# A change to a kernel

A Trainium2 kernel in raw Bass. Each change is traced through the code before it is run; then its result is given, and at the end why.

## The inputs

From the reference program:

~~~python
D_MODEL = 1024
BATCH = 1
SEQ = 512
DEPTH = 2
M_HEADS = 4
M_HEAD_DIM = 256
M_WIDTH = M_HEADS * M_HEAD_DIM
M_CHUNK = 128
CONV_WIDTH = 5
ATT_SLOTS = 8
ATT_HEAD_DIM = 64
ATT_PATTERNS = ((128, 1), (512, 4), (2048, 16))
N_PATTERNS = 3
ATT_HEADS = ATT_SLOTS * N_PATTERNS
ATT_WIDTH = ATT_HEADS * ATT_HEAD_DIM
ATT_OUT = ATT_SLOTS * ATT_HEAD_DIM
D_FF = -(-8 * D_MODEL // (3 * 256)) * 256
DN_ALPHA = (2 * DEPTH) ** 0.25
DN_BETA = (8 * DEPTH) ** -0.25
LN_EPS = 1e-5
NEG = -1e30
IN_SECTIONS = (2 * M_WIDTH, M_WIDTH, M_WIDTH, 4 * M_HEADS, 3 * ATT_WIDTH, 2 * D_MODEL)
N_IN = sum(IN_SECTIONS)
HEAD_DIM = 64
EPS = 1e-6
LRU_WIDTH = D_MODEL // 2
LRU_BLOCKS = 8
LRU_BLOCK = LRU_WIDTH // LRU_BLOCKS
LRU_CONV = 4
LRU_C = 8.0
SB_HEADS = 8
SB_WIDTH = SB_HEADS * HEAD_DIM
Q_BLOCK = 128
N_EVEN_SPLITS = 5
SWA_HEADS = D_MODEL // HEAD_DIM
SWA_KV_HEADS = 4
SWA_GROUP = SWA_HEADS // SWA_KV_HEADS
WINDOW = 128
D_FF_2 = 2816
FFN_CONV = 3
N_EVEN = (DEPTH + 1) // 2
def setup_inputs(seed=0):
    out = dict(first_inputs(seed))
    for name, value in second_inputs(seed + 1).items():
        if name != "x":
            out[name + "_2"] = value
    return out
def setup_inputs(seed=0):
    import zlib
    import numpy as np
    out = dict(_drawn_inputs(seed))
    spreads = {}
    factors = {'conv_w': 5.983,
     'conv_b': 64.0,
     'gn_w': 8.0,
     'b_ada': 5.513,
     'norm_mix_g_2': 8.0,
     'norm_ffn_g_2': 7.621,
     'ev_conv_b_2': 4.595,
     'ev_ba_2': 8.0,
     'ev_bx_2': 8.0,
     'ev_qn_g_2': 8.0,
     'ev_kn_g_2': 21.799,
     'od_qn_g_2': 24.319,
     'od_kn_g_2': 28.196,
     'od_sinks_2': 64.0,
     'ffn_conv_b_2': 8.0}
    for name, (base, spread) in spreads.items():
        noise = np.random.default_rng([zlib.crc32(name.encode()), seed]).standard_normal(out[name].shape)
        drawn = base * np.exp(spread * noise) if base else spread * noise
        out[name] = __import__('jax').numpy.asarray(drawn.astype(out[name].dtype))
    for name, factor in factors.items():
        out[name] = (out[name] * factor).astype(out[name].dtype)
    return out
~~~

## The kernel

This version passes the check below. Parts that the changes do not touch are left out, as marked.

~~~python
from collections import deque
from contextlib import ExitStack
import numpy as np
import concourse.bass as bass
from concourse import mybir
from concourse.alu_op_type import AluOpType as ALU
F32 = mybir.dt.float32
F32R = mybir.dt.float32r
ACT = mybir.ActivationFunctionType
AX = mybir.AxisListType
S = 512
D = 1024
NT = D // 128
FF = 2816
FT = FF // 128
ALPHA = float(4 ** 0.25)
LN_EPS = 1e-5
RMS_EPS = 1e-6
NEG = -1e30
SLOPES = [float(np.float32(2.0) ** np.float32(-8.0 * h / 24)) for h in range(1, 25)]
OFF = [0, 512, 896, 1152, 1280]
NRAW, NSPLIT, AHEAD = 5, 4, 3
CH = 1024
KB = 1024
BASE = 16512
ARENA = BASE + 112 * KB + 256
C_ID, C_ONE, C_TRI, C_ND1, C_ND2, C_GI, C_COL = 0, 128, 256, 384, 512, 640, 672
C_SEL = 680
NCONST = C_SEL + 512
def shape_constants():
# ... lines 31 to 49 left out
    for b in range(4):
        key = 128 * b - 64 + w
        dist = np.abs(p + 64 - w)
        ok = (dist <= 64) & (key >= 0) & (key < S)
        nd0[:, 256 * b:256 * b + 256] = np.where(ok, -1.0 * dist, -1e33)
# ... lines 55 to 69 stand in the diff
    return plan, at
class Null:
    shape = ()
    def __getitem__(self, _):
        return self
    def rearrange(self, *_, **__):
        return self
    def bitcast(self, _):
        return self
    def unsqueeze(self, _):
        return self
    def to_broadcast(self, _):
        return self
class Queues:
# ... lines 84 to 87 left out
    def wait(self, eng, *tokens):
        need = {}
        stack = list(tokens)
        while stack:
            t = stack.pop()
            if t is None:
                continue
            if isinstance(t, list):
                stack += t
            else:
                need[t[0]] = max(need.get(t[0], 0), t[1])
        for s, v in need.items():
            if self.seen[eng].get(s, 0) < v:
                self.seen[eng][s] = v
                self.q[eng].append((s, v, None))
    def op(self, eng, fn, *tokens, sem=None, by=1):
        self.wait(eng, *tokens)
# ... lines 105 to 109 left out
    def now(self):
        return [(e, self.count[e]) for e in ("pe", "act", "dve", "pool") if self.count.get(e)]
class Ring:
    def __init__(self, tiles, tokens=()):
        self.free = deque((t, list(tokens)) for t in tiles)
    def get(self):
        t, w = self.free.popleft()
        return t, w
    def put(self, t, *tokens):
        self.free.append((t, list(tokens)))
def program(nc, A, out, order):
    dry = order is None
    Q = Queues()
# ... lines 123 to 127 left out
    def dma(fn, sem, *w):
        return Q.op("sp", fn, *w, sem=sem, by=16)
    def at(name, kb, shape, dt=F32, base=ARENA):
        if dry:
            return Null()
        n = names[name] = names.get(name, 0) + 1
        return nc.alloc_sbuf_tensor_at(f"{name}_{n}", list(shape), dt, offset=base + int(kb * KB))
    def ring(name, kb, n, width, dt=F32, tokens=(), base=ARENA):
        step = width * 4 / KB
        return Ring([at(f"{name}{i}", kb + i * step, [128, width], dt, base) for i in range(n)], tokens)
# ... lines 138 to 140 left out
    H = at("H", 52, [128, NT, S], F32, BASE)
    UH = at("UH", 68, [128, NT, S], F32R, BASE)
    UL = at("UL", 84, [128, NT, S], F32R, BASE)
    CO = at("CO", 100, [128, NCONST], F32, BASE)
    plan, nvec = vec_plan()
    ngrp = -(-nvec // 128)
# ... lines 147 to 149 left out
    AD = at("AD", cb, [128, 4, 48], F32, BASE)
    cb += 0.75
    SM = at("SM", cb, [128, 160], F32, BASE)
    cb += 0.625
    ST = at("ST", cb, [128, 3, 2, 4, 8], F32, BASE)
    cb += 0.75
    CL = at("CL", cb, [128, 4, 4, 4], F32, BASE)
    cb += 0.25
    EM = at("EM", cb, [128, 2, 4, 4], F32, BASE)
# ... lines 159 to 161 left out
    ident = CO[:, C_ID:C_ID + 128]
# ... lines 163 to 167 left out
    def vec(name, i, j, n=1):
        a = plan[(name, i)][0] + j
        return VT[:, a:a + n]
    PS = Ring([Null()] * 8 if dry else [nc.psum_tensor(f"ps{i}", [128, 512], F32).__enter__() for i in range(8)])
    def mm(o, l, r, start, stop, *w, inc=False, skip=False):
        return pe(lambda e: e.matmul(o, l, r, start=start, stop=stop, skip_group_check=skip), *w, inc=inc)
    def tr(o, i, idn, *w, inc=False):
        return pe(lambda e: e.transpose(o, i, idn), *w, inc=inc)
    def copy(eng, o, i, *w):
        if eng == "act":
            return act(lambda e: e.activation(o, i, ACT.Copy), *w)
        return Q.op(eng, lambda e: e.tensor_copy(o, i), *w)
    def af(o, i, f, *w, **k):
        return act(lambda e: e.activation(o, i, f, **k), *w)
    def tt(o, a, b, op, *w, eng="dve"):
        return Q.op(eng, lambda e: e.tensor_tensor(o, a, b, op), *w)
    def ts(o, a, s1, s2, op0, op1, *w, eng="dve"):
        if s2 is None:
            return Q.op(eng, lambda e: e.tensor_scalar(o, a, s1, None, op0), *w)
        return Q.op(eng, lambda e: e.tensor_scalar(o, a, s1, s2, op0, op1), *w)
    def stt(o, a, s, b, op0, op1, *w):
        return dve(lambda e: e.scalar_tensor_tensor(out=o, in0=a, scalar=s, in1=b, op0=op0, op1=op1), *w)
    def recip(o, i, *w):
        return dve(lambda e: e.reciprocal(o, i), *w)
# ... lines 192 to 198 left out
    def load(i):
        split, name, lay, k0, kn, c0, cw = order[i]
        slot = i % NRAW
        W = A[name][lay]
        src = W[k0 * 128:(k0 + kn) * 128, c0:c0 + cw].rearrange("(t p) n -> p t n", p=128)
        dst = raws[slot][:, 0:kn * cw].rearrange("p (t n) -> p t n", t=kn)
        tok = dma(lambda e: e.dma_start(dst, src), f"w{slot}", raw_free[slot])
# ... lines 206 to 213 left out
        raw, hi, lo = raws[c["slot"]], his[s], los[s]
        t1 = copy("act", hi[:, 0:n], raw[:, 0:n], c["tok"], sp_free[s])
        t2 = tt(lo[:, 0:n], raw[:, 0:n], hi[:, 0:n].bitcast(F32), ALU.subtract, t1, sp_free[s], eng="pool")
        raw_free[c["slot"]] = [t2]
        raw_done.add(i)
        c.update(hi=hi, lo=lo, s=s, w1=[t1], w2=[t2])
    st["nsplit"] = 0
    def pump(i):
        j = st["nsplit"]
        while True:
            while st["load"] < len(order) and (st["load"] < NRAW or (st["load"] - NRAW) in raw_done):
                load(st["load"])
                st["load"] += 1
            if j > min(i + AHEAD, len(order) - 1) or j >= st["load"]:
                break
            if order[j][0]:
                if sp_open[st["split"] % NSPLIT]:
                    break
                splitw(j)
            j += 1
        st["nsplit"] = j
    def weights(spec):
        i = st["get"]
        st["get"] += 1
        if dry:
            used.append(spec)
            return {"i": i, "hi": Null(), "lo": Null(), "raw": Null(), "w1": [], "w2": [], "tok": None}
        assert order[i] == spec
        pump(i)
        c = chunk[i]
        c["i"] = i
        if not spec[0]:
            c["raw"] = raws[c["slot"]]
        else:
            assert "hi" in c
        return c
    def weights_done(c, tok):
        if dry:
            return
        if "s" in c:
            sp_open[c["s"]] = False
            sp_free[c["s"]] = [tok]
        else:
            raw_free[c["slot"]] = [tok]
            raw_done.add(c["i"])
    def mm3(o, wh, wl, xh, xl, first, last, wtok, xtok):
# ... lines 260 to 281 stand in the diff
            c = weights((True, name, lay, k0, 2, c0, 512))
            for kt in range(2):
                k = k0 + kt
                for (cols, m), (bank, bw) in zip(blocks, banks):
                    o = bank[0:m, :]
                    wh, wl = (c[x][:, kt * 512:(kt + 1) * 512] for x in ("hi", "lo"))
# ... lines 288 to 293 left out
    def hilo(hi, lo, src, w, eng="dve"):
        t1 = copy("act", hi, src, w)
        t2 = tt(lo, src, hi.bitcast(F32), ALU.subtract, t1, w, eng=eng)
        return t1, t2
    CS = SM[:, 0:16]
    cs_tok = []
    def ada_units():
        free = []
# ... lines 302 to 308 stand in the diff
                        w, k = c["raw"][:, kt * 512:(kt + 1) * 512], CS[:, cc + k0 + kt:cc + k0 + kt + 1]
                        if k0 + kt == 0:
                            t = ts(ACC[:, :], w, k, None, ALU.mult, None, c["tok"], t)
                        else:
                            t = stt(ACC[:, :], w, k, ACC[:, :], ALU.mult, ALU.add, c["tok"], t)
                    weights_done(c, t)
                    yield
                bank, bw = PS.get()
# ... lines 317 to 323 stand in the diff
                    ad_done.add((blk, q // 4))
                yield
    ad_done = set()
# ... lines 327 to 329 left out
        for _ in range(n):
            if next(fill, 1) == 1:
                break
    def need_ada(blk, part):
        while (blk, part) not in ad_done:
            next(fill)
# ... lines 336 to 354 stand in the diff
            elif name in ("conv_w", "ffn_conv_w_2", "ev_conv_w_2"):
                src = A[name][i].rearrange("a (r p) -> (a r) p", p=128)
            else:
                src = A[name][i].rearrange("(r p) -> r p", p=128)
            r = 0
            while r < nr:
# ... lines 361 to 367 stand in the diff
        bg_tok = dma(lambda e, i=i: e.dma_start(BG[:, i:i + 1], A["b_gates"][i].rearrange("(a b) -> a b", b=1)), "c3")
# ... lines 369 to 384 stand in the diff
    skb_tok = copy("dve", SKB, bank[:, 0:16], tok)
    PS.put(bank, skb_tok)
    C8 = SM[:, 52:56]
    t = stt(C8, vec("ev_lam_2", 0, 0, 4), -1.0, vec("ev_lam_2", 0, 0, 4), ALU.mult, ALU.min, vt_tok)
    t = af(C8, C8, ACT.Exp, t)
    t = af(C8, C8, ACT.Ln, t, bias=1.0)
    LM = SM[:, 56:60]
    t1 = ts(LM, vec("ev_lam_2", 0, 0, 4), -1.0, 0.0, ALU.mult, ALU.max, vt_tok)
    t = tt(C8, C8, LM, ALU.add, t, t1)
    c8_tok = ts(C8, C8, 8.0, None, ALU.mult, None, t)
    QG = SM[:, 60:64]
# ... lines 396 to 422 stand in the diff
    def spread(cols, Dt, lhs, w):
        t = tt(Dt[:, :, :], ident.unsqueeze(1).to_broadcast([128, 4, 128]),
               cols.unsqueeze(2).to_broadcast([128, 4, 128]), ALU.mult, w)
        bank, bw = PS.get()
        tok = mm(bank[:, :], lhs, Dt[:, :, :].rearrange("p a b -> p (a b)"), True, True, t, bw, inc=True)
        return bank, tok
# ... lines 429 to 434 stand in the diff
        sq, R, w0 = norm_tiles()
        pm, tok = mean
        if mod:
            blk, jsc, jsh, part = mod
            ta = [need_ada(blk, p) for p in part]
            ta = ts(S1, ad(blk, jsc), 1.0, None, ALU.add, None, ta, w0)
            tb = tt(B1, S1, b, ALU.mult, ta)
            mt = tt(B1, B1, ad(blk, jsh), ALU.add, tb)
        gt = ts(GB, b, keep, None, ALU.mult, None, w0)
        vb, vw = PS.get()
        for kt in range(NT):
            t = stt(H[:, kt, :], pm[:, :], -1.0 / D, H[:, kt, :], ALU.mult, ALU.add, tok, htok[kt])
            htok[kt] = t
            s, sw = sq.get()
            t = af(s[:, :], H[:, kt, :], ACT.Square, t, sw)
            vt = total(vb, vw, s[:, :], kt, NT, t)
            sq.put(s, vt)
# ... lines 452 to 502 stand in the diff
        while tasks or live:
            if tasks:
                live.append(tasks.popleft())
            live = [g for g in live if next(g, live) is not live]
            step(len(tasks))
    def first_attention(lay, ut):
        w0 = Q.now()
# ... lines 510 to 549 left out
        def head(g, h):
# ... lines 551 to 554 left out
            W = 256 if g == 0 else 128
            V = VA[g % 2]
# ... lines 557 to 629 left out
        L = lins()
# ... lines 631 to 635 left out
        yt = []
        def tail():
            RR = at("RR", 70, [8, 3, 2, S])
            MI = at("MI", 82, [8, 2, S])
# ... lines 640 to 665 left out
            for j in range(4):
# ... lines 667 to 674 left out
                yt.append(list(hilo(YBH[:, j, :], YBL[:, j, :], NUM[:, 0, j, :], [t, w0])))
                yield
        return YBH, YBL, yt, tail()
    def first_mlstm(lay, ut, tail):
# ... lines 679 to 685 stand in the diff
        box = {}
        def gates():
            bank, tok = lin_tile("w_in", lay, 4096, NT, UH, UL, ut)
            t = af(Z16[0:16, :], bank[0:16, :], ACT.Identity, tok, bg_tok, w0, bias=BG[:, lay:lay + 1])
            PS.put(bank, t)
            for j in range(4):
                t1 = dma(lambda e, j=j: e.dma_start(G4[:, j, :], Z16[4 * j:4 * j + 4, :]), "c5", t, w0)
            box["g"] = t1
            yield
        def lins():
# ... lines 696 to 705 left out
            for h in range(4):
                made[h] = []
                for i, f0 in enumerate((2 * h, 2 * h + 1, 8 + 2 * h, 9 + 2 * h)):
# ... lines 709 to 717 left out
                    t = ts(q[:, :], pad[:, 0:512], vec("conv_w", lay, f0, 1), vec("conv_b", lay, f0, 1),
                           ALU.mult, ALU.add, t, qw)
                    for k in range(1, 5):
                        t = stt(q[:, :], pad[:, k:k + 512], vec("conv_w", lay, 16 * k + f0, 1), q[:, :],
                                ALU.mult, ALU.add, t)
# ... lines 723 to 764 stand in the diff
        PD = [at("PF", 32, [128, 1280]), at("PB", 37, [128, 1280])]
# ... lines 766 to 775 stand in the diff
        def head(h):
            while len(made.get(h, ())) < 4:
                next(L, None)
            qk = made[h]
# ... lines 780 to 788 stand in the diff
            pd_free = rel["PD"]
            for sb in range(4):
                bank, bw = PS.get()
# ... lines 792 to 794 left out
                for d in range(2):
                    c0, c1 = (sb * 128, 512) if d == 0 else (0, sb * 128 + 128)
# ... lines 797 to 853 left out
            for v in range(2):
                b0, t0 = nb[(0, v)]
                b1, t1 = nb[(1, v)]
                x, xw = xr_.get()
                ta = tt(HV[v][:, :], b0[:, :], NB[0][:, :], ALU.mult, t0, nt_, rel["HV"])
                tb_ = tt(x[:, :], b1[:, :], NB[1][:, :], ALU.mult, t1, nt_, xw)
                PS.put(b0, ta)
                PS.put(b1, tb_)
# ... lines 862 to 887 stand in the diff
                if h:
                    next(tasks[h - 1], None)
                if h < 4:
# ... lines 891 to 896 left out
    def first_block(lay, ut, htok):
        YBH, YBL, ybt, tail = first_attention(lay, ut)
        YA, yat = first_mlstm(lay, ut, tail)
        w0 = Q.now()
        YAH, YAL = at("YAH", 32, [128, NT, S], F32R), at("YAL", 48, [128, NT, S], F32R)
        SH, SL = at("SH", 16, [128, NT, S], F32R), at("SL", 64, [128, NT, S], F32R)
        sg = ring("sg", 80, 6, 512, tokens=w0)
        yt = []
# ... lines 905 to 913 left out
        w1 = Q.now()
        stk = []
        for m in range(NT):
# ... lines 917 to 928 left out
                r.append((s, t))
            t = tt(r[0][0][:, :], r[0][0][:, :], r[1][0][:, :], ALU.add, r[0][1], r[1][1])
            sg.put(r[1][0], t)
# ... lines 932 to 938 stand in the diff
        sg = ring("fg", 88, 3, 520, tokens=w0)
# ... lines 940 to 946 stand in the diff
                t = copy("act", s[:, 2:514], bank[:, :], tok, sw)
                PS.put(bank, t)
                x, xw = sg.get()
                t = ts(x[:, 0:512], s[:, 0:512], vec("ffn_conv_w_2", lay, m, 1), vec("ffn_conv_b_2", lay, m, 1),
                       ALU.mult, ALU.add, t, z, xw)
                for k in (1, 2):
                    t = stt(x[:, 0:512], s[:, k:k + 512], vec("ffn_conv_w_2", lay, 22 * k + m, 1), x[:, 0:512],
                            ALU.mult, ALU.add, t)
                sg.put(s, t)
                s = x
                t = af(s[:, 0:512], s[:, 0:512], ACT.Silu, t)
# ... lines 958 to 970 stand in the diff
        for t_, (x, xt) in enumerate(zip(tiles, toks)):
            s, sw = tmp.get()
            t = af(s[:, 0:512], x, ACT.Square, xt, sw)
            tok = mm(bank[0:8, :], CO[:, C_GI + 8 * t_:C_GI + 8 * t_ + 8], s[:, 0:512], t_ == 0, t_ == n - 1,
                     t, bw, inc=True)
# ... lines 976 to 989 left out
    def even_layer(ut, htok):
        w0 = Q.now()
        YH, YL = at("YH", 0, [128, NT, S], F32R), at("YL", 16, [128, NT, S], F32R)
        XR, GR = at("XR", 32, [128, 4, S]), at("GR", 40, [128, 4, S])
        QK = at("QK", 48, [128, 8, S])
        V = at("V", 64, [128, 4, 512])
        BD = at("BD", 72, [128, 2, 4, 128])
        RG = [at(f"RG{i}", 76 + 2 * i, [8, S]) for i in range(2)]
# ... lines 998 to 1000 left out
        for a, wn in enumerate(("ev_wa_2", "ev_wx_2")):
            for par in range(2):
                src = A[wn][0].rearrange("(t x) k j -> x k t j", x=2)[par]
                bd_tok = dma(lambda e, a=a, par=par, src=src: e.dma_start(
                    BD[64 * par:64 * par + 64, a, :, 64 * par:64 * par + 64], src), "c6", t)
        yt = [None] * 8
# ... lines 1007 to 1014 stand in the diff
                qt.append(t)
            G = lin_rows("ev_w_in_2", 0, 2048, [(slice(128 * b, 128 * b + 128), 128) for b in range(4)], UH, UL, ut)
            next(G)
# ... lines 1018 to 1029 left out
                bank, tok = lin_tile("ev_w_in_2", 0, 128 * i, NT, UH, UL, ut)
# ... lines 1031 to 1041 left out
                bank, tok = lin_tile("ev_w_in_2", 0, 512 + 128 * i, NT, UH, UL, ut)
# ... lines 1043 to 1075 left out
        L, R = lins(), lru()
        while next(L, L) is not L:
            next(R, None)
        for _ in R:
            pass
        nq, nk = nqk
        w1 = Q.now()
        zr = Ring([at(f"zs{i}", (32, 37, 42, 72)[i], [128, 1280]) for i in range(4)], w1)
        spr = Ring([at(f"sp{i}", 77 + 5 * i, [128, 1280]) for i in range(3)], w1)
        box = {}
# ... lines 1086 to 1136 left out
        for h in range(8):
            if h < 7:
                next(hs[h + 1])
            next(hs[h])
            if h < 6:
# ... lines 1142 to 1148 stand in the diff
        QT = at("QT", 32, [128, NT, S])
        KT_ = at("KT", 48, [128, 2, 640])
        V = at("OV", 53, [128, 4, 256])
# ... lines 1152 to 1154 left out
        pts = ring("op", 83, 2, 1024, tokens=w0)
        RG = at("ORG", 91, [8, S])
        tmp = ring("otmp", 93, 1, 512, tokens=w0)
# ... lines 1158 to 1166 stand in the diff
                kt.append([t, z])
            kn = head_norm([KT_[:, i, 128:640] for i in range(2)], kt, QG[:, 3:4], tmp, RG, 4, w0)
            next(kn)
            cs = [weights((True, "od_w_in_2", 0, 4 * i, 4, 1280, 256)) for i in range(2)]
# ... lines 1171 to 1196 left out
                    bank, tok = lin_tile("od_w_in_2", 0, 128 * i, NT, UH, UL, ut)
# ... lines 1198 to 1222 left out
        def head(h):
# ... lines 1224 to 1241 left out
            t = ts(mx, mx, SKB[:, h:h + 1], -1.0, ALU.max, ALU.mult, t, skb_tok)
            t0 = af(ex, mx, ACT.Exp, t, wm, bias=SKB[:, h:h + 1])
            for b in range(4):
# ... lines 1245 to 1251 stand in the diff
            for b in range(4):
# ... lines 1253 to 1258 stand in the diff
                bank, bw = PS.get()
                lo_ = 1 if half == 0 else 0
                for n in range(lo_, 4):
                    c0 = 512 * half + 128 * n
# ... lines 1263 to 1272 left out
            for b in range(4):
                for n in range(2):
                    if b == 0 and n == 0:
                        continue
                    last = mm(pv[po:po + 64, b * 128:(b + 1) * 128], V[:, b - 1 + n, kv * 64:(kv + 1) * 64],
                              p[:, 256 * b + 128 * n:256 * b + 128 * n + 128], n == 0 or b == 0, n == 1,
                              et, vt, pw, inc=b == 3 and n == 1)
            pts.put(p, last)
            if x:
                u = hilo(YH[:, i, :], YL[:, i, :], pv[:, :], [last, w0])
                PS.put(pv, *u)
# ... lines 1284 to 1290 stand in the diff
    ta = ts(S1, ad(0, 1), 1.0, None, ALU.add, None, ta)
    ut, htok = [], []
    for kt in range(NT):
        bank, bw = PS.get()
        for b in range(4):
            tok = tr(bank[:, b * 128:(b + 1) * 128], X0[:, b, kt * 128:(kt + 1) * 128], ident, xn_tok, bw, inc=b == 3)
        s, sw = sq.get()
        t1 = ts(s[:, :], bank[:, :], S1[:, kt:kt + 1], ad(0, 0, kt, 1), ALU.mult, ALU.add, tok, ta, sw)
# ... lines 1299 to 1304 left out
    for lay in range(2):
        mean = first_block(lay, ut, htok)
        ut = norm_ln(htok, mean, vec("ln1_g", lay, 0, 8), vec("ln1_b", lay, 0, 8), ALPHA, (lay, 4, 3, (1, 2)))
        mean = ffn(lay, ut, htok, lay, False)
# ... lines 1309 to 1320 stand in the diff
        tt_ = []
        for half in range(2):
            bank, bw = PS.get()
            for i in range(4):
                kt = 4 * half + i
                tok = tr(bank[:, i * 128:(i + 1) * 128], H[:, kt, b * 128:(b + 1) * 128], ident, htok[kt], bw,
                         inc=i == 3)
# ... lines 1328 to 1331 left out
    Q.wait("sp", done)
# ... lines 1333 to 1336 left out
def emit(nc, Q):
    with ExitStack() as ctx:
        sems = {s: ctx.enter_context(nc.semaphore(f"s_{s}")) for s in Q.count}
# ... lines 1340 to 1374 left out
    arrays, A = {}, {}
# ... lines 1376 to 1379 left out
        A[name] = nc.dram_tensor(f"in_{name}", a.shape, _mybir.dt.from_np(a.dtype), kind="ExternalInput").ap()
# ... lines 1381 to 1385 left out
~~~

## The check

Each version is built for the chip and then run in the instruction-level simulator with its race detector on. The run must end, and the outputs must be finite and agree with the reference within bounds. A version can fail by a data race, a semaphore race, a deadlock, NaN or inf, wrong values, a read of memory that it has not written, or a refusal by the build. The simulator fills memory that was never written with NaN and refuses most reads of bytes that still belong to an earlier tile. The race detector takes semaphore waits and drains, with what follows from them, as order. Queue order serves between TensorE's matmuls and transposes, except in the row-tile case below; on another engine it does not order a compute instruction's write after an earlier compute instruction's read, whatever the distance. It also counts as data races, when nothing orders them, two engines on one PSUM bank and 32-partition quadrant, reads included; two matmuls from different row tiles of one tiling mode into one bank and quadrant; and two Pool instructions in which different Q7 cores both read or both write the same 16 partitions, the cores being counted from each operand's start partition. A wait on an engine's compute instruction covers its earlier compute instructions. Most reads of SBUF or PSUM bytes last written under another tensor's name are refused, padding included.

## Change 1, to the kernel above

~~~diff
--- before.py
+++ after.py
@@ -55,15 +55,17 @@
         ok = (w > p) & (w <= p + 128) & ((w >= 128) | (b > 0))
         swa[:, 256 * b:256 * b + 256] = np.where(ok, 0.0, NEG)
     return c, nd0, swa
-VECS = [("b_ada", 48, 2), ("conv_w", 80, 2), ("conv_b", 16, 2), ("gn_w", 8, 2),
+VECS = [("c", 8, 1), ("c_2", 8, 1), ("b_ada", 48, 2), ("conv_w", 80, 2), ("conv_b", 16, 2), ("gn_w", 8, 2),
         ("ln1_g", 8, 2), ("ln1_b", 8, 2), ("ln2_g", 8, 2), ("ln2_b", 8, 2),
-        ("c", 8, 1), ("c_2", 8, 1), ("ada_b_2", 48, 2), ("norm_mix_g_2", 8, 2),
+        ("ada_b_2", 48, 2), ("norm_mix_g_2", 8, 2),
         ("norm_ffn_g_2", 8, 2), ("ev_conv_w_2", 16, 1), ("ev_conv_b_2", 4, 1), ("ev_ba_2", 4, 1),
         ("ev_bx_2", 4, 1), ("ev_lam_2", 4, 1), ("ffn_conv_w_2", 66, 2), ("ffn_conv_b_2", 22, 2),
         ("ev_qn_g_2", 1, 1), ("ev_kn_g_2", 1, 1), ("od_qn_g_2", 1, 1), ("od_kn_g_2", 1, 1)]
 def vec_plan():
     at, plan = 0, {}
     for name, rows, n in VECS:
+        if name == "conv_w":
+            at = 128
         for i in range(n):
             plan[(name, i)] = (at, rows)
             at += rows
@@ -260,22 +262,25 @@
         mm(o, wh, xh, first, False, wtok[0], xtok)
         mm(o, wh, xl, False, False)
         return mm(o, wl, xh, False, last, wtok[1], inc=last)
-    def lin_tile(name, lay, c0, KT, XH, XL, xtok):
+    def lin_tiles(tiles, KT, XH, XL, xtok):
         filler(1)
-        bank, bw = PS.get()
+        banks = [PS.get() for _ in tiles]
+        toks = [None] * len(tiles)
         for k0 in range(0, KT, 8):
             kn = min(8, KT - k0)
-            c = weights((True, name, lay, k0, kn, c0, 128))
-            Q.wait("pe", bw)
+            cs = [weights((True, name, lay, k0, kn, c0, 128)) for name, lay, c0 in tiles]
             for kt in range(kn):
                 k = k0 + kt
-                last = kt == kn - 1
-                mm(bank[:, :], c["hi"][:, kt * 128:(kt + 1) * 128], XH[:, k, :], k == 0, False, c["w1"], xtok[k])
-                mm(bank[:, :], c["hi"][:, kt * 128:(kt + 1) * 128], XL[:, k, :], False, False)
-                tok = mm(bank[:, :], c["lo"][:, kt * 128:(kt + 1) * 128], XH[:, k, :], False, k == KT - 1,
-                         c["w2"], inc=last)
-            weights_done(c, tok)
-        return bank, tok
+                for i, (c, (bank, bw)) in enumerate(zip(cs, banks)):
+                    wh, wl = (c[x][:, kt * 128:(kt + 1) * 128] for x in ("hi", "lo"))
+                    mm(bank[:, :], wh, XH[:, k, :], k == 0, False, c["w1"], xtok[k][0], bw)
+                    mm(bank[:, :], wl, XH[:, k, :], False, False, c["w2"])
+                    toks[i] = mm(bank[:, :], wh, XL[:, k, :], False, k == KT - 1, xtok[k][1], inc=kt == kn - 1)
+            for c, tok in zip(cs, toks):
+                weights_done(c, tok)
+        return [(bank, tok) for (bank, _), tok in zip(banks, toks)]
+    def lin_tile(name, lay, c0, KT, XH, XL, xtok):
+        return lin_tiles([(name, lay, c0)], KT, XH, XL, xtok)[0]
     def lin_rows(name, lay, c0, blocks, XH, XL, xtok):
         banks = [PS.get() for _ in blocks]
         for k0 in range(0, NT, 2):
@@ -302,7 +307,7 @@
         for blk, (wn, cc) in enumerate((("w_ada", 0), ("w_ada", 0), ("ada_w_2", 8), ("ada_w_2", 8))):
             bn = "b_ada" if blk < 2 else "ada_b_2"
             for q in range(12):
-                t = [vt_tok, cs_tok, free]
+                t = [vt0_tok, cs_tok, free]
                 for k0 in range(0, 8, 2):
                     c = weights((False, wn, blk % 2, k0, 2, 512 * q, 512))
                     for kt in range(2):
@@ -317,7 +322,8 @@
                 for m in range(4):
                     tok = mm(bank[:, m:m + 1], ACC[:, m * 128:(m + 1) * 128], onec, True, True, t, bw, inc=m == 3)
                 free = [tok]
-                t = tt(AD[:, blk, 4 * q:4 * q + 4], bank[:, 0:4], vec(bn, blk % 2, 4 * q, 4), ALU.add, tok, vt_tok)
+                t = tt(AD[:, blk, 4 * q:4 * q + 4], bank[:, 0:4], vec(bn, blk % 2, 4 * q, 4), ALU.add, tok,
+                       vt0_tok if blk < 2 else vt_tok)
                 PS.put(bank, t)
                 ad_tok[(blk, q // 4)] = t
                 if q % 4 == 3:
@@ -336,19 +342,24 @@
         return ad_tok[(blk, part)]
     def ad(blk, j, t=0, n=8):
         return AD[:, blk, 8 * j + t:8 * j + t + n]
-    c_tok = dma(lambda e: e.dma_start(CO[:, :], A["const"]), "c0")
     rows = at("rows", 0, [128, ngrp, 128])
     z_tok = pool(lambda e: e.memset(rows[:, :, :], 0.0))
     X0 = at("X0", 8, [128, 4, D])
-    x_tok = dma(lambda e: e.dma_start(X0[:, :, :], A["x"][0].rearrange("(b p) d -> p b d", p=128)), "c1")
-    v_tok = None
+    v_tok, v0_tok = None, None
     for name, nr, n in VECS:
+        if name == "conv_w":
+            v0_tok = v_tok
+            c_tok = dma(lambda e: e.dma_start(CO[:, :], A["const"]), "c0")
+            x_tok = dma(lambda e: e.dma_start(X0[:, :, :], A["x"][0].rearrange("(b p) d -> p b d", p=128)), "c1")
+            if not dry:
+                pump(-AHEAD - 1)
+        vs = "c2" if v0_tok else "c9"
         for i in range(n):
             a, _ = plan[(name, i)]
             if nr == 1:
                 for x in range(2):
                     v_tok = dma(lambda e, a=a, x=x, name=name: e.dma_start(
-                        rows[a % 128:a % 128 + 1, a // 128, 64 * x:64 * x + 64], A[name]), "c2", z_tok)
+                        rows[a % 128:a % 128 + 1, a // 128, 64 * x:64 * x + 64], A[name]), vs, z_tok)
                 continue
             if name in ("c", "c_2", "ev_ba_2", "ev_bx_2", "ev_lam_2"):
                 src = A[name].rearrange("a (r p) -> (a r) p", p=128)
@@ -361,7 +372,7 @@
                 g, q = divmod(a + r, 128)
                 m = min(nr - r, 128 - q)
                 v_tok = dma(lambda e, g=g, q=q, m=m, r=r, src=src: e.dma_start(
-                    rows[q:q + m, g, :], src[r:r + m, :]), "c2", z_tok)
+                    rows[q:q + m, g, :], src[r:r + m, :]), vs, z_tok)
                 r += m
     BG = SM[0:16, 16:18]
     for i in range(2):
@@ -369,16 +380,41 @@
     SK = SM[0:1, 20:36]
     sk_tok = dma(lambda e: e.dma_start(SK, A["od_sinks_2"]), "c3")
     vt_tok = []
-    for g0 in range(0, ngrp, 4):
+    S1, B1, GB = (SM[:, 64 + 8 * i:72 + 8 * i] for i in range(3))
+    EPS_LN, EPS_RMS, WARM = SM[:, 104:105], SM[:, 105:106], SM[:, 106:107]
+    DN = SM[:, 120:128]
+    def turn(g0, n, w):
         bank, bw = PS.get()
-        n = min(4, ngrp - g0)
         for g in range(n):
-            tok = tr(bank[:, g * 128:(g + 1) * 128], rows[:, g0 + g, :], ident, c_tok, v_tok, bw, inc=g == n - 1)
+            tok = tr(bank[:, g * 128:(g + 1) * 128], rows[:, g0 + g, :], ident, c_tok, w, bw, inc=g == n - 1)
         t = copy("dve", VT[:, g0 * 128:(g0 + n) * 128], bank[:, 0:n * 128], tok)
         PS.put(bank, t)
-        vt_tok.append(t)
+        return t
+    def first_norm():
+        ncol = SM[:, 128:136]
+        sqt = at("sqt", 24, [128, D])
+        lt = []
+        for b in range(4):
+            xb = X0[:, b, :]
+            m = ncol[:, b:b + 1]
+            t = dve(lambda e, m=m, xb=xb: e.tensor_reduce(m, xb, AX.X, ALU.add), x_tok)
+            t = ts(m, m, 1.0 / D, None, ALU.mult, None, t)
+            t = ts(xb, xb, m, None, ALU.subtract, None, t)
+            v = ncol[:, 4 + b:5 + b]
+            t = af(sqt[:, :], xb, ACT.Square, t, lt, accum_out=v)
+            lt = [t]
+            t = ts(v, v, 1.0 / D, LN_EPS, ALU.mult, ALU.add, t)
+            t = af(v, v, ACT.Sqrt, t)
+            t = recip(v, v, t)
+            t = ts(xb, xb, v, None, ALU.mult, None, t)
+        return t
+    vt0_tok = turn(0, 1, v0_tok)
     for i, cn in enumerate(("c", "c_2")):
-        cs_tok.append(af(CS[:, 8 * i:8 * i + 8], vec(cn, 0, 0, 8), ACT.Silu, vt_tok))
+        cs_tok.append(af(CS[:, 8 * i:8 * i + 8], vec(cn, 0, 0, 8), ACT.Silu, vt0_tok))
+    eps_tok = [dve(lambda e: e.memset(EPS_LN, LN_EPS)), dve(lambda e: e.memset(EPS_RMS, RMS_EPS))]
+    xn_tok = first_norm()
+    for g0 in range(1, ngrp, 4):
+        vt_tok.append(turn(g0, min(4, ngrp - g0), v_tok))
     SKB = SM[:, 36:52]
     bank, bw = PS.get()
     tok = mm(bank[:, 0:16], CO[0:1, C_ONE:C_ONE + 128], SK, True, True, sk_tok, c_tok, bw, inc=True)
@@ -396,27 +432,6 @@
     t = None
     for i, (vn, sc) in enumerate((("ev_qn_g_2", 0.125), ("ev_kn_g_2", 1.0), ("od_qn_g_2", 0.125), ("od_kn_g_2", 1.0))):
         qg_tok = ts(QG[:, i:i + 1], vec(vn, 0, 0, 1), sc, None, ALU.mult, None, vt_tok)
-    S1, B1, MC, RC, GB = (SM[:, 64 + 8 * i:72 + 8 * i] for i in range(5))
-    EPS_LN, EPS_RMS = SM[:, 104:105], SM[:, 105:106]
-    eps_tok = [dve(lambda e: e.memset(EPS_LN, LN_EPS)), dve(lambda e: e.memset(EPS_RMS, RMS_EPS))]
-    MM_, EX, DN = SM[:, 112:116], SM[:, 116:120], SM[:, 120:128]
-    ncol = SM[:, 128:136]
-    sqt = at("sqt", 24, [128, D])
-    lt = []
-    for b in range(4):
-        xb = X0[:, b, :]
-        m = ncol[:, b:b + 1]
-        t = dve(lambda e, m=m, xb=xb: e.tensor_reduce(m, xb, AX.X, ALU.add), x_tok)
-        t = ts(m, m, 1.0 / D, None, ALU.mult, None, t)
-        t = ts(xb, xb, m, None, ALU.subtract, None, t)
-        v = ncol[:, 4 + b:5 + b]
-        t = af(sqt[:, :], xb, ACT.Square, t, lt, accum_out=v)
-        lt = [t]
-        t = ts(v, v, 1.0 / D, LN_EPS, ALU.mult, ALU.add, t)
-        t = af(v, v, ACT.Sqrt, t)
-        t = recip(v, v, t)
-        t = ts(xb, xb, v, None, ALU.mult, None, t)
-    xn_tok = t
     def norm_tiles():
         w = Q.now()
         return ring("nrm", 88, 2, 512, tokens=w), at("nrd", 92, [128, S]), w
@@ -429,6 +444,10 @@
     def rstd(dst, src, scale, eps, w):
         t = af(dst, src, ACT.Sqrt, w, eps_tok, scale=scale, bias=eps)
         return recip(dst, dst, t)
+    def warm():
+        wt = box_sqrt.get("t")
+        box_sqrt["t"] = af(WARM, EPS_LN, ACT.Sqrt, eps_tok, wt)
+    box_sqrt = {}
     def total(bank, bw, x, i, n, *w):
         return mm(bank[:, :], ones, x, i == 0, i == n - 1, *w, bw, inc=True)
     def norm_ln(htok, mean, g, b, keep, mod):
@@ -452,51 +471,79 @@
         PS.put(pm, htok[-1])
         tok = rstd(R[:, :], vb[:, :], 1.0 / D, EPS_LN, [vt, w0])
         PS.put(vb, tok)
-        ut = []
+        if not mod:
+            warm()
+            sb, sbw = PS.get()
+            for kt in range(NT):
+                t = stt(H[:, kt, :], H[:, kt, :], g[:, kt:kt + 1], R[:, :], ALU.mult, ALU.mult, tok, htok[kt])
+                t = ts(H[:, kt, :], H[:, kt, :], keep, GB[:, kt:kt + 1], ALU.mult, ALU.add, t, gt)
+                htok[kt] = [t]
+                s, sw = sq.get()
+                t = af(s[:, :], H[:, kt, :], ACT.Square, t, sw)
+                vt = total(sb, sbw, s[:, :], kt, NT, t)
+                sq.put(s, vt)
+            return sb, vt
+        ut = split_tiles(sq, lambda kt, s, sw: ts(
+            s, H[:, kt, :], S1[:, kt:kt + 1], B1[:, kt:kt + 1], ALU.mult, ALU.add,
+            first(kt, stt(H[:, kt, :], H[:, kt, :], g[:, kt:kt + 1], R[:, :], ALU.mult, ALU.mult, tok, htok[kt])),
+            mt, sw))
         for kt in range(NT):
-            t = stt(H[:, kt, :], H[:, kt, :], g[:, kt:kt + 1], R[:, :], ALU.mult, ALU.mult, tok, htok[kt])
-            if mod:
+            htok[kt] = [af(H[:, kt, :], H[:, kt, :], ACT.Identity, ut[kt][0], gt, scale=keep, bias=GB[:, kt:kt + 1])]
+        return ut
+    def first(kt, tok):
+        return tok
+    def split_tiles(sq, make):
+        ut, back = [], None
+        for kt in range(NT + 1):
+            if kt < NT:
                 s, sw = sq.get()
-                t1 = ts(s[:, :], H[:, kt, :], S1[:, kt:kt + 1], B1[:, kt:kt + 1], ALU.mult, ALU.add, t, mt, sw)
-                u = list(hilo(UH[:, kt, :], UL[:, kt, :], s[:, :], t1))
-                sq.put(s, *u)
-                ut.append(u)
-            htok[kt] = [af(H[:, kt, :], H[:, kt, :], ACT.Identity, t, gt, ut[-1:] and ut[-1],
-                           scale=keep, bias=GB[:, kt:kt + 1])]
+                t1 = make(kt, s[:, :], sw)
+                hi = copy("act", UH[:, kt, :], s[:, :], t1)
+            if back:
+                k, r, h = back
+                lo = tt(UL[:, k, :], r[:, :], UH[:, k, :].bitcast(F32), ALU.subtract, h)
+                sq.put(r, lo)
+                ut.append([h, lo])
+            back = (kt, s, hi)
         return ut
-    def norm_rms(htok, g, mod):
+    def norm_rms(htok, squares, g, mod):
         sq, R, w0 = norm_tiles()
         blk, jsc, jsh, part = mod
         ta = [need_ada(blk, p) for p in part]
         ta = ts(S1, ad(blk, jsc), 1.0, None, ALU.add, None, ta, w0)
         mt = tt(S1, S1, g, ALU.mult, ta)
-        vb, vw = PS.get()
-        for kt in range(NT):
-            s, sw = sq.get()
-            t = af(s[:, :], H[:, kt, :], ACT.Square, htok[kt], sw)
-            vt = total(vb, vw, s[:, :], kt, NT, t)
-            sq.put(s, vt)
+        vb, vt = squares
         tok = rstd(R[:, :], vb[:, :], 1.0 / D, EPS_RMS, [vt, w0])
         PS.put(vb, tok)
-        ut = []
-        for kt in range(NT):
-            s, sw = sq.get()
-            t = tt(s[:, :], H[:, kt, :], R[:, :], ALU.mult, tok, sw, htok[kt])
-            t1 = ts(s[:, :], s[:, :], S1[:, kt:kt + 1], ad(blk, jsh, kt, 1), ALU.mult, ALU.add, t, mt)
-            u = list(hilo(UH[:, kt, :], UL[:, kt, :], s[:, :], t1))
-            sq.put(s, *u)
-            ut.append(u)
-        return ut
-    def residual(name, lay, KT, XH, XL, xtok, htok, gate, means=False):
-        pm, pw = PS.get() if means else (None, None)
+        def make(kt, s, sw):
+            t = tt(s, H[:, kt, :], R[:, :], ALU.mult, tok, sw, htok[kt])
+            return ts(s, s, S1[:, kt:kt + 1], ad(blk, jsh, kt, 1), ALU.mult, ALU.add, t, mt)
+        return split_tiles(sq, make)
+    def residual(name, lay, KT, XH, XL, xtok, htok, gate, sums):
+        warm()
+        if sums == "squares":
+            sq = ring("rsq", 88, 2, 512, tokens=Q.now())
+        pm, pw = PS.get() if sums else (None, None)
+        tok = None
+        def add(m):
+            if sums == "means":
+                return total(pm, pw, H[:, m, :], m, NT, htok[m])
+            s, t = held.pop()
+            r = total(pm, pw, s[:, :], m, NT, t)
+            sq.put(s, r)
+            return r
+        held = []
         for m in range(NT):
             bank, tok = lin_tile(name, lay, m * 128, KT, XH, XL, xtok)
+            if sums and m:
+                add(m - 1)
             t = stt(H[:, m, :], bank[:, :], gate[:, m:m + 1], H[:, m, :], ALU.mult, ALU.add, tok, htok[m])
             PS.put(bank, t)
             htok[m] = [t]
-            if means and m:
-                total(pm, pw, H[:, m - 1, :], m - 1, NT, htok[m - 1])
-        return (pm, total(pm, pw, H[:, NT - 1, :], NT - 1, NT, htok[NT - 1])) if means else None
+            if sums == "squares":
+                s, sw = sq.get()
+                held.append((s, af(s[:, :], H[:, m, :], ACT.Square, t, sw)))
+        return (pm, add(NT - 1)) if sums else None
     def roll(tasks, step):
         live = []
         tasks = deque(tasks)
@@ -679,7 +726,9 @@
         w0 = Q.now()
         VM = at("VM", 46, [128, 4, D])
         G4 = at("G4", 62, [4, 4, S])
-        Z16 = at("Z16", 90.25, [128, S])
+        Z16 = at("Z16", 40, [128, S])
+        ONE = at("ONE", 42, [4, S])
+        RT = at("RT", 86.25, [4, 4, S])
         qk_tiles = [at(f"mq{i}", 70 + 2 * i, [128, S]) for i in range(6)]
         vm_tok = []
         made = {}
@@ -723,42 +772,49 @@
                     padr.put(pad, t)
                     t = af(q[:, :], q[:, :], ACT.Silu, t)
                     made[h].append((q, t))
+        def scan(o, a, b, init, op0, op1, *w):
+            return dve(lambda e: e.tensor_tensor_scan(o, a, b, init, op0, op1), *w)
+        def gate_rows():
+            o_t = dve(lambda e: e.memset(ONE[:, :], 1.0), w0)
+            F4 = G4[:, 1:4:2, :]
+            t = stt(RT[:, 0:2, :], F4, -1.0, F4, ALU.mult, ALU.min, box["g"], w0)
+            t = af(RT[:, 0:2, :], RT[:, 0:2, :], ACT.Exp, t)
+            t = af(RT[:, 0:2, :], RT[:, 0:2, :], ACT.Ln, t, bias=1.0)
+            yield
+            t = stt(RT[:, 2:4, :], F4, 0.0, RT[:, 0:2, :], ALU.min, ALU.subtract, t)
+            rev = [slice(0, S), slice(S - 1, None, -1)]
+            fs = [scan(RT[:, d, rev[d]], ONE[:, :], RT[:, 2 + d, rev[d]], 0.0, ALU.mult, ALU.add, t, o_t)
+                  for d in range(2)]
+            yield
+            at_ = [tt(G4[:, 2 * d, :], G4[:, 2 * d, :], RT[:, d, :], ALU.subtract, fs) for d in range(2)]
+            mt = [scan(G4[:, 1 + 2 * d, rev[d]], ONE[:, :], G4[:, 2 * d, rev[d]], NEG, ALU.mult, ALU.max, at_)
+                  for d in range(2)]
+            box["nt"] = mt
+            yield
+            et = stt(RT[:, 0:2, :], RT[:, 0:2, :], -1.0, F4, ALU.mult, ALU.subtract, mt)
+            yield
+            bank, bw = PS.get()
+            for r in range(4):
+                src = (G4[:, 0, :], G4[:, 2, :], RT[:, 0, :], RT[:, 1, :])[r]
+                for b in range(4):
+                    tok = tr(bank[:, 16 * r + 4 * b:16 * r + 4 * b + 4], src[:, b * 128:(b + 1) * 128],
+                             CO[0:4, 0:4], et, at_, bw, inc=b == 3)
+            t = copy("dve", CL[:, :, :, :].rearrange("p a b c -> p (a b c)"), bank[:, 0:64], tok, w0)
+            PS.put(bank, t)
+            box["cl"] = t
+            box["em"] = af(EM[:, :, :, :], CL[:, 2:4, :, :], ACT.Exp, t, w0)
         L = lins()
         for _ in gates():
             pass
+        GR_ = gate_rows()
         for _ in tail:
             next(L, None)
+            next(GR_, None)
+        for _ in GR_:
+            pass
         w1 = Q.now()
         YA = at("YA", 16, [128, NT, S])
-        RT = at("RT", 32, [4, 4, S])
-        ONE = at("ONE", 42, [4, S])
-        NR = at("NR", 86.125, [4, 2, S])
         box.update(qk=Ring(qk_tiles, w1), pad=ring("pad", 82, 1, 520, tokens=w1), w=w1)
-        o_t = dve(lambda e: e.memset(ONE[:, :], 1.0), w1)
-        F4 = G4[:, 1:4:2, :]
-        t = stt(RT[:, 0:2, :], F4, -1.0, F4, ALU.mult, ALU.min, box["g"], w1)
-        t = af(RT[:, 0:2, :], RT[:, 0:2, :], ACT.Exp, t)
-        t = af(RT[:, 0:2, :], RT[:, 0:2, :], ACT.Ln, t, bias=1.0)
-        t = stt(RT[:, 2:4, :], F4, 0.0, RT[:, 0:2, :], ALU.min, ALU.subtract, t)
-        def scan(o, a, b, init, op0, op1, *w):
-            return dve(lambda e: e.tensor_tensor_scan(o, a, b, init, op0, op1), *w)
-        rev = [slice(0, S), slice(S - 1, None, -1)]
-        fs = [scan(RT[:, d, rev[d]], ONE[:, :], RT[:, 2 + d, rev[d]], 0.0, ALU.mult, ALU.add, t, o_t)
-              for d in range(2)]
-        at_ = [tt(G4[:, 2 * d, :], G4[:, 2 * d, :], RT[:, d, :], ALU.subtract, fs) for d in range(2)]
-        mt = [scan(G4[:, 1 + 2 * d, rev[d]], ONE[:, :], G4[:, 2 * d, rev[d]], NEG, ALU.mult, ALU.max, at_)
-              for d in range(2)]
-        nt = ts(NR[:, :, :], F4, -1.0, None, ALU.mult, None, mt, w1)
-        et = stt(RT[:, 0:2, :], RT[:, 0:2, :], -1.0, F4, ALU.mult, ALU.subtract, mt)
-        bank, bw = PS.get()
-        for r in range(4):
-            src = (G4[:, 0, :], G4[:, 2, :], RT[:, 0, :], RT[:, 1, :])[r]
-            for b in range(4):
-                tok = tr(bank[:, 16 * r + 4 * b:16 * r + 4 * b + 4], src[:, b * 128:(b + 1) * 128],
-                         CO[0:4, 0:4], et, at_, bw, inc=b == 3)
-        t = copy("dve", CL[:, :, :, :].rearrange("p a b c -> p (a b c)"), bank[:, 0:64], tok, w1)
-        PS.put(bank, t)
-        em = af(EM[:, :, :, :], CL[:, 2:4, :, :], ACT.Exp, t, w1)
         while "v" not in box:
             next(L, None)
         w2 = Q.now()
@@ -766,10 +822,10 @@
         xr_ = ring("xr", 42, 2, 512, tokens=w2)
         HV = [at(f"HV{i}", 62 + 2 * i, [128, S]) for i in range(2)]
         DT = at("DT", 66, [128, 4, 128])
-        SQ = at("SQ", 66, [128, S])
         NB = [at("NB0", 84.125, [128, S]), at("NB1", 68, [128, S])]
+        SQ = [at("SQ", 66, [128, S]), NB[1]]
         NA = [at(f"NA{i}", 90.25 + 2 * i, [128, S]) for i in range(2)]
-        cl_t = t
+        nt, cl_t, em = box["nt"], box["cl"], box["em"]
         ya_tok = []
         BO = [0, 128, 384, 768]
         rel = {k: w2 for k in ("NA", "PD", "DN", "DT", "NB", "HV")}
@@ -780,9 +836,9 @@
             nt_ = []
             for d in range(2):
                 bank, bw = PS.get()
-                tok = mm(bank[:, :], CO[0:4, h:h + 1].to_broadcast([4, 128]), NR[:, d, :], True, True,
+                tok = mm(bank[:, :], CO[0:4, h:h + 1].to_broadcast([4, 128]), G4[:, 1 + 2 * d, :], True, True,
                          nt, bw, inc=True)
-                t = copy("act", NA[d][:, :], bank[:, :], tok, rel["NA"])
+                t = af(NA[d][:, :], bank[:, :], ACT.Copy, tok, rel["NA"], scale=-1.0)
                 PS.put(bank, t)
                 nt_.append(t)
             ptk = [[], []]
@@ -862,26 +918,29 @@
                 t = tt(HV[v][:, :], HV[v][:, :], x[:, :], ALU.add, ta, tb_)
                 xr_.put(x, t)
                 hv.append(t)
+            yield
             pm, bw = PS.get()
             for v in range(2):
                 tok = total(pm, bw, HV[v][:, :], v, 2, hv[v])
+            sqs = []
+            for v in range(2):
+                t = stt(HV[v][:, :], pm[:, :], -1.0 / 256, HV[v][:, :], ALU.mult, ALU.add, tok)
+                sqs.append(af(SQ[v][:, :], HV[v][:, :], ACT.Square, t, tk, hv))
+                hv[v] = t
+            PS.put(pm, hv[1])
             yield
             bank, bw = PS.get()
             for v in range(2):
-                t = stt(HV[v][:, :], pm[:, :], -1.0 / 256, HV[v][:, :], ALU.mult, ALU.add, tok)
-                hv[v] = t
-                t = af(SQ[:, :], HV[v][:, :], ACT.Square, t, bank_t if v else tk)
-                bank_t = total(bank, bw, SQ[:, :], v, 2, t)
+                bank_t = total(bank, bw, SQ[v][:, :], v, 2, sqs[v])
             rel["DT"] = [bank_t]
-            PS.put(pm, hv[1])
-            yield
             t = rstd(NB[0][:, :], bank[:, :], 1.0 / 256, EPS_LN, [bank_t, hv])
             PS.put(bank, t)
             for v in range(2):
                 t2 = stt(YA[:, 2 * h + v, :], HV[v][:, :], vec("gn_w", lay, 2 * h + v, 1), NB[0][:, :],
                          ALU.mult, ALU.mult, t, w1)
                 ya_tok.append(t2)
-            rel["NB"] = rel["HV"] = [t2]
+            rel["HV"] = [t2]
+            rel["NB"] = [t2, bank_t]
         tasks = [head(h) for h in range(4)]
         for h in range(5):
             for _ in range(4):
@@ -932,7 +991,7 @@
             u = hilo(SH[:, m, :], SL[:, m, :], r[0][0][:, :], [t, w1])
             sg.put(r[0][0], *u)
             stk.append(list(u))
-        return residual("w_out", lay, NT, SH, SL, stk, htok, ad(lay, 2), True)
+        return residual("w_out", lay, NT, SH, SL, stk, htok, ad(lay, 2), "means")
     def ffn(lay, ut, htok, blk, conv):
         w0 = Q.now()
         GH, GL = at("GH", 0, [128, FT, S], F32R), at("GL", 44, [128, FT, S], F32R)
@@ -940,7 +999,10 @@
         n1, n2, n3 = ("ffn_w_gate_2", "ffn_w_up_2", "ffn_w_down_2") if conv else ("w1", "w3", "w2")
         gt = []
         for m in range(FT):
-            bank, tok = lin_tile(n1, lay, 128 * m, NT, UH, UL, ut)
+            if m == 0:
+                (bank, tok), ahead = lin_tiles([(n1, lay, 0), (n2, lay, 0)], NT, UH, UL, ut)
+            else:
+                bank, tok = lin_tile(n1, lay, 128 * m, NT, UH, UL, ut)
             s, sw = sg.get()
             if conv:
                 z = pool(lambda e, s=s: e.memset(s[:, 0:2], 0.0), sw)
@@ -958,13 +1020,14 @@
             else:
                 t = af(s[:, 0:512], bank[:, :], ACT.Silu, tok, sw)
                 PS.put(bank, t)
-            bank, tok = lin_tile(n2, lay, 128 * m, NT, UH, UL, ut)
+            bank, tok = lin_tile(n2, lay, 128 * m, NT, UH, UL, ut) if m else ahead
             t = tt(s[:, 0:512], s[:, 0:512], bank[:, :], ALU.mult, t, tok)
             PS.put(bank, t)
             u = hilo(GH[:, m, :], GL[:, m, :], s[:, 0:512], [t, w0])
             sg.put(s, *u)
             gt.append(list(u))
-        return residual(n3, lay, FT, GH, GL, gt, htok, ad(blk, 5), not conv)
+        return residual(n3, lay, FT, GH, GL, gt, htok, ad(blk, 5),
+                        (None if lay else "squares") if conv else "means")
     def head_norm(tiles, toks, gcol, tmp, RG, sel_n, wr):
         bank, bw = PS.get()
         n = len(tiles)
@@ -1007,8 +1070,9 @@
         vt, nqk = [], []
         def lins():
             qt = []
+            two = lin_tiles([("ev_w_in_2", 0, 1024), ("ev_w_in_2", 0, 1152)], NT, UH, UL, ut)
             for i in range(8):
-                bank, tok = lin_tile("ev_w_in_2", 0, 1024 + 128 * i, NT, UH, UL, ut)
+                bank, tok = two[i] if i < 2 else lin_tile("ev_w_in_2", 0, 1024 + 128 * i, NT, UH, UL, ut)
                 yield
                 t = copy("act", QK[:, i, :], bank[:, :], tok, w0)
                 PS.put(bank, t)
@@ -1142,7 +1206,7 @@
                 next(hs[h + 2])
             next(hs[h], None)
             filler(2)
-        residual("ev_w_out_2", 0, NT, YH, YL, yt, htok, ad(2, 2))
+        return residual("ev_w_out_2", 0, NT, YH, YL, yt, htok, ad(2, 2), "squares")
     def odd_layer(ut, htok):
         w0 = Q.now()
         YH, YL = at("OYH", 0, [128, NT, S], F32R), at("OYL", 16, [128, NT, S], F32R)
@@ -1158,9 +1222,8 @@
         mk_tok = dma(lambda e: e.dma_start(MK[:, :], A["swa"]), "c7", w0)
         kt, vt, qt, kd, yt = [], [], {}, [], []
         def lins():
-            for i in range(2):
-                bank, tok = lin_tile("od_w_in_2", 0, 1024 + 128 * i, NT, UH, UL, ut)
-                yield
+            two = lin_tiles([("od_w_in_2", 0, 1024), ("od_w_in_2", 0, 1152)], NT, UH, UL, ut)
+            for i, (bank, tok) in enumerate(two):
                 z = pool(lambda e, i=i: e.memset(KT_[:, i, 0:128], 0.0), w0)
                 t = copy("act", KT_[:, i, 128:640], bank[:, :], tok, w0)
                 PS.put(bank, t)
@@ -1245,7 +1308,6 @@
                 te = af(sc[:, b * 256:(b + 1) * 256], sc[:, b * 256:(b + 1) * 256], ACT.Exp, t,
                         bias=mx[:, b:b + 1], accum_out=dn[:, b:b + 1])
             yield
-            yield
             t = tt(dn, dn, ex, ALU.add, te, t0)
             t = recip(dn, dn, t)
             tn = []
@@ -1253,6 +1315,7 @@
                 tn.append(ts(sc[:, b * 256:(b + 1) * 256], sc[:, b * 256:(b + 1) * 256], dn[:, b:b + 1], None,
                              ALU.mult, None, t))
             small.put(sm, tn)
+            yield
             p, ptw = pts.get()
             et = []
             for half in range(2):
@@ -1284,7 +1347,7 @@
                 yt.append(list(u))
         L = lins()
         roll([head(h) for h in range(16)], lambda left: next(L, None) if left % 2 == 0 else filler(1))
-        residual("od_w_out_2", 0, NT, YH, YL, yt, htok, ad(3, 2))
+        return residual("od_w_out_2", 0, NT, YH, YL, yt, htok, ad(3, 2), "squares")
     w0 = Q.now()
     sq, _, _ = norm_tiles()
     ta = [need_ada(0, 0)]
@@ -1309,12 +1372,12 @@
         if lay == 0:
             ut = norm_ln(htok, mean, vec("ln2_g", 0, 0, 8), vec("ln2_b", 0, 0, 8), ALPHA, (1, 1, 0, (0,)))
         else:
-            norm_ln(htok, mean, vec("ln2_g", 1, 0, 8), vec("ln2_b", 1, 0, 8), 1.0, None)
+            squares = norm_ln(htok, mean, vec("ln2_g", 1, 0, 8), vec("ln2_b", 1, 0, 8), 1.0, None)
     for lay in range(2):
-        ut = norm_rms(htok, vec("norm_mix_g_2", lay, 0, 8), (2 + lay, 1, 0, (0, 1)))
-        (even_layer, odd_layer)[lay](ut, htok)
-        ut = norm_rms(htok, vec("norm_ffn_g_2", lay, 0, 8), (2 + lay, 4, 3, (1, 2)))
-        ffn(lay, ut, htok, 2 + lay, True)
+        ut = norm_rms(htok, squares, vec("norm_mix_g_2", lay, 0, 8), (2 + lay, 1, 0, (0, 1)))
+        squares = (even_layer, odd_layer)[lay](ut, htok)
+        ut = norm_rms(htok, squares, vec("norm_ffn_g_2", lay, 0, 8), (2 + lay, 4, 3, (1, 2)))
+        squares = ffn(lay, ut, htok, 2 + lay, True)
     w0 = Q.now()
     OT = at("OT", 0, [128, 4, D])
     for b in range(4):
~~~

### Trace

1. Hunks in order.
- VECS: `c`, `c_2`, `b_ada` move first, and `conv_w` starts at row 128.
- `lin_tiles`: several PSUM banks and weight chunks open together, lo-weight product second.
- `ada_units`: waits on `vt0_tok`.
- Loads: new semaphore c9, CO and X0 loads moved, `pump(-AHEAD - 1)`.
- `turn`, `first_norm`: SM columns renamed, group 0 transposed first.
- `warm`, `split_tiles`, `norm_ln`, `norm_rms`, `residual` with "squares" and a ring `rsq` at 88.
- `first_mlstm`: Z16 to 40, ONE and RT allocated early, NR removed, `gate_rows` run beside the attention tail.
- `head`: reads G4 instead of NR, ACT scale -1.0, SQ pair aliasing NB[1], one yield moved.
- ffn, even and odd layers: two tiles at once, squares returned, one yield moved.

2. Vector plan. 8 + 8 + 96 = 112 rows, then 128. The rest is 160+32+16+64 = 272, 96, 32, 16, 16, 132, 44 and 4, or 612. The total is 740, so ngrp = 6; it was 724 and also 6. Turns are (0,1), (1,4), (5,1), all six groups. Rows 112..127 of group 0 are covered by the memset.

3. Does group 0's transpose see all its writes? c9 carries four DMAs (c, c_2, two b_ada: 16..63 and 64..111) and `v0_tok` is the full count. Each waits on `z_tok`. The c2 DMAs start at group 1. CO is waited through `c_tok`. `vt0_tok if blk < 2 else vt_tok` covers ada_b_2, which lies in later groups; that list is filled before the first filler.

4. `pump(-AHEAD - 1)`: i = -4, so the limit is -1. Five loads issue, then `j > -1` breaks with j = 0, and nsplit stays 0. The raw buffers lie below H at 52 KB, while rows sits at ARENA + 0. No overlap.

5. SM columns: S1 64..71, B1 72..79, GB 80..87, EPS 104 and 105, WARM 106, DN 120..127, ncol 128..135. They are disjoint. Whether an omitted line uses MM_ or EX cannot be seen.

6. `lin_tiles` with two chunks. weights(i) splits through i+3, opening four slots. weights(i+1) finds i+4's slot open and breaks, but chunk i+1 already has "hi". No deadlock results. Each bank has its own start on k = 0 and stop on the final XL product, and `c["w2"]` and `xtok[k][1]` precede the lo reads.

7. `split_tiles` on a two-tile ring: kt 0 takes one, kt 1 takes the other, then tile 0 is put back before kt 2. At kt = 8 only the last lo is done. The H update by ACT waits for `ut[kt][0]`, whose chain follows make's read of H. `rsq` takes `Q.now()`; m = 1 returns tile 0 before taking another. The conv ffn of lay 1 passes None and no caller uses the result.

8. `gate_rows` space: RT is [4,4,512] fp32, 8 KB, 86.25..94.25. The tail's RR is 70..82 and MI 82..86. ARENA is 16512 + 114688 + 256 = 131456; the SBUF page gives 224 KiB active, so 97920 bytes remain, and RT ends at 96512. It fits. Z16 is 40..42 and ONE 42..44, below VM at 46; where the attention's other tiles lie is in left-out lines. `box["g"]` is waited on by the first `stt`, so all four c5 DMAs have finished reading Z16.

9. Removal of NR. Formerly `nt = ts(NR[:, :, :], F4, -1.0, ...)` copied the running maxima to 86.125..90.125, and each head's matmul read NR. Now every head reads `G4[:, 1 + 2 * d, :]`. The sign is restored by `ACT.Copy, ..., scale=-1.0`. The question is whether G4 is alive for all four heads.
G4 is `at("G4", 62, [4, 4, S])`: four rows of 2 KB per partition. Row 0 is 62..64, row 1 is 64..66, row 2 is 66..68 and row 3 is 68..70, on partitions 0..3.
The head tiles are HV0 62..64, HV1 64..66, DT and SQ 66..68, NB1 68..70. So HV1 lies exactly on row 1 and NB1 exactly on row 3, the two rows now read per head.

10. By hand. Head 0 reads rows 1 and 3 as written by the scans; its own later writes come after its PE products, so its broadcast is right. It then writes `HV[v][:, :]` for v = 1 into 64..66 on all 128 partitions, and `SQ[1]`, which is NB[1], into 68..70 by the Square. Nothing rewrites G4 after `mt`. Head 2 starts in the h = 2 round, after head 0's normal end in the h = 1 round. Its matmul with d = 0 reads bytes last written under the name HV1, and with d = 1 bytes last written under NB1. The only waits are `nt`, the old scan token, and `bw`. Head 3 meets the same. The simulator refuses such a read.

11. Head 1 is closer. In each h = 1 round head 0 advances first, then presumably head 1 (the line is left out). Head 0's NB1 or HV1 write may precede or trail head 1's read. If it trails, DVE's write waits on head 0's products and on nt_, and a data race with PE's read of G4 is conceivable; the number of yields inside the omitted lines decides. If it precedes, head 1's read is already the refused one. A race is thus schedule-dependent, while the stale read is certain by head 2.

12. SQ[1] = NB[1]: the `x` product reads NB1 before, and `sqs` waits on `hv`, which follows that read on DVE. `rel["NB"] = [t2, bank_t]` covers the ones-matmul that reads it. Sound where printed.

13. Remaining places: odd attention's moved yield keeps `small.put` after `tn`. `warm` writes its own column, chained by its own token. Neither fails.

14. Weighing: the G4 rows now outlive the allocation that once ended when NR was made. This is met in the first mLSTM, before any output, and holds on every schedule for heads 2 and 3. A race for head 1 is the second possibility. Forecast: the run should be stopped on a read of G4 bytes that belong to HV1 or NB1.

Verdict before the run: it reads memory that it has not written, or goes out of bounds (chance of passing: 4 in 100).

### Result

The version failed with a data race.

~~~text
RaceCondition: Single-core race (core 0)
WRITE(NB1_1_117) without proper synchronization with prior op READ(G4_1_95) which is PE instruction #1857, but this WRITE is only synchronized with PE instructions through #1855.
Prior Instruction I-2358 :  PE Matmult wait:S[s_act]>=309 out=[dt.float32@ps6_set:[[512, 128], [1, 512]]] in=[dt.float32@G4_1_95_set+1536:[[2048, 4], [1, 512]], dt.float32@CO_1_65_set+1:[[1192, 4], [0, 128]]] start_tensor_calc=True stop_tensor_calc=True tile_size=(32, 128) tile_position=(0, 0)  update:S[s_pe]++1
Current Instruction I-17392 : ACT Activation wait:S[s_pe]>=515 out=[dt.float32@NB1_1_117_set:[[512, 128], [1, 512]]] in=[dt.float32@ps7_set:[[512, 128], [1, 512]], 0, 1, 0] func=ActivationFunctionType.Copy  update:S[s_act]++1
~~~

## Trying a fix

Step 11 found this race. The prior read is head 1's broadcast (`CO_1_65_set+1`) from G4 row 3 (`+1536`), PE #1857; head 0's ACT copy into `NB1_1_117`, not a DVE write, is covered only through #1855. Private rows must again outlive all heads, which also cures HV1.

~~~diff
--- before.py
+++ after.py
@@ -815,4 +815,6 @@
         w1 = Q.now()
         YA = at("YA", 16, [128, NT, S])
+        NR = at("NR", 86.125, [4, 2, S])
+        box["nt"] = copy("dve", NR[:, :, :], G4[:, 1:4:2, :], box["nt"], w1)
         box.update(qk=Ring(qk_tiles, w1), pad=ring("pad", 82, 1, 520, tokens=w1), w=w1)
         while "v" not in box:
@@ -837,5 +839,5 @@
             for d in range(2):
                 bank, bw = PS.get()
-                tok = mm(bank[:, :], CO[0:4, h:h + 1].to_broadcast([4, 128]), G4[:, 1 + 2 * d, :], True, True,
+                tok = mm(bank[:, :], CO[0:4, h:h + 1].to_broadcast([4, 128]), NR[:, d, :], True, True,
                          nt, bw, inc=True)
                 t = af(NA[d][:, :], bank[:, :], ACT.Copy, tok, rel["NA"], scale=-1.0)
~~~

NR takes 86.125 to 90.125, between NB0's end and NA0 at 90.25. Its copy waits on `w1`, after the last readers of RT, and precedes `w2`, which guards the first HV and NB writes, so G4 is dead before they land. The copy keeps the sign, and ACT still applies `scale=-1.0`. No bank is added. The remaining risk is a second fault in the later changed parts, such as the head's moved yield or the squares ring, which this run never reached. Chance of passing: 80 in 100.

The patched version passed the check.

The run confirms that the patch cures the race: G4's last read is now the copy into NR, and `w2` follows it. What it gives up is the removal of NR. The negation on ACT and the early `gate_rows` stay, though the copy waits for all of `w1`. That the racing write is head 0's rests on left-out lines, so it is only likely. The line that writes NB1, and with it the wait of its first write on `w2`, is not printed either. No single hunk was tested alone, and nothing was run on a chip.

## Why change 1 failed

The deciding rule is the checker's: accesses by different engines to the same bytes, at least one of them a write, need a semaphore wait, a drain or what follows from these. Head 1's matmul waits only for `nt` and `bw`, and nothing printed makes the other head's write wait for it. The message agrees: the write is ordered after PE instructions through #1855, and the read is #1857.

Before the change, NR protected these lines. It lay outside every printed head tile, and it was filled from G4 before `w2` was taken, the token on which the first writes over G4's place wait.

A chip would be harmed. The architecture page of the Trainium skill calls unsynchronised concurrent access to the same memory a real hazard, and later heads would broadcast overwritten rows.

The trace in hindsight. Steps 9 and 10 found the right bytes, but steps 11 and 14 ranked the outcomes wrongly. Step 14 treats the stale read by heads 2 and 3 as the likely stop, and step 11 sets the race aside as "schedule-dependent". That assumed that head 2 would be reached. Head 1 starts earlier, beside head 0, and whichever of its read and head 0's write is issued first, no printed line orders the two.

Step 11 also says "DVE's write", which fits HV1 but not NB1, and step 10 names only the Square into NB1. The printed `tb_` product reads `NB[1]` before that Square, so an earlier writer had to exist. The refusal for heads 2 and 3, and a conflict of HV1 with row 1, were never shown by a run. The patched version has neither, since its broadcasts read NR.

To carry over. When an edit drops a copied buffer and lets later loop trips read the original, compare the original's byte range with every tile written in the loop. Then ask, for the first overlapping trip, which wait orders its read against the other trip's write; without one, a race can be reported before any stale read.
